# A change to a kernel

A Trainium2 kernel in Tile. Each change is traced through the code before it is run; then its result is given, and at the end why.

## The inputs

From the reference program:

~~~python
D_MODEL = 2048
BATCH = 1
SEQ = 256
DEPTH = 2
N_MIXERS = 3
ROPE_THETA = 500000.0
ROPE_FRACTION = 4
Q_BLOCK = 128
NORM_EPS = 1e-6
ADA_CHUNKS = 6
FFN_HIDDEN = -(-8 * D_MODEL // (3 * 256)) * 256
DA_HEADS = D_MODEL // 128
DA_QK_DIM = 64
DA_V_DIM = 2 * DA_QK_DIM
DA_Q_COLS = DA_HEADS * 2 * DA_QK_DIM
DA_IN = 2 * DA_Q_COLS + DA_HEADS * DA_V_DIM
SSD_INNER = 2 * D_MODEL
SSD_HEAD_DIM = 64
SSD_HEADS = SSD_INNER // SSD_HEAD_DIM
SSD_GROUPS = 8
SSD_HPG = SSD_HEADS // SSD_GROUPS
SSD_STATE = 128
SSD_CONV = 4
SSD_CHUNK = 128
SSD_CONV_DIM = SSD_INNER + 2 * SSD_GROUPS * SSD_STATE
SSD_IN = SSD_INNER + SSD_CONV_DIM + SSD_HEADS
SA_HEADS = D_MODEL // 128
SA_KV_HEADS = 4
SA_HEAD_DIM = 128
SA_REP = SA_HEADS // SA_KV_HEADS
IDX_HEADS = 16
IDX_DIM = 64
TOPK_MAX = 256
SA_IN = SA_HEADS * SA_HEAD_DIM + 2 * SA_KV_HEADS * SA_HEAD_DIM + IDX_HEADS * IDX_DIM + IDX_DIM + IDX_HEADS
kernel_name = 'hybrid_diffattn_ssd_dsa_block'
~~~

The reference program's inputs, by name, type and shape:

~~~text
x: float32 [1, 256, 2048]
c: float32 [1, 2048]
positions: int32 [1, 256]
norm1_g: float32 [2, 2048]
norm2_g: float32 [2, 2048]
ada_w: float32 [2, 2048, 12288]
ada_b: float32 [2, 12288]
ffn_w_gate_up: float32 [2, 2048, 11264]
ffn_w_down: float32 [2, 5632, 2048]
da_w_in: float32 [1, 2048, 6144]
da_w_out: float32 [1, 2048, 2048]
da_q_norm_g: float32 [1, 64]
da_k_norm_g: float32 [1, 64]
da_lambda_q1: float32 [1, 64]
da_lambda_k1: float32 [1, 64]
da_lambda_q2: float32 [1, 64]
da_lambda_k2: float32 [1, 64]
da_subln_g: float32 [1, 128]
ssd_w_in: float32 [1, 2048, 10304]
ssd_conv_w: float32 [1, 4, 6144]
ssd_conv_b: float32 [1, 6144]
ssd_dt_bias: float32 [1, 64]
ssd_a_log: float32 [1, 64]
ssd_d_skip: float32 [1, 64]
ssd_norm_g: float32 [1, 4096]
ssd_w_out: float32 [1, 4096, 2048]
sa_w_in: float32 [0, 2048, 4176]
sa_w_out: float32 [0, 2048, 2048]
sa_q_norm_g: float32 [0, 128]
sa_k_norm_g: float32 [0, 128]
sa_idx_k_norm_g: float32 [0, 64]
~~~

## The kernel

This version passes the check below. Parts that the changes do not touch are left out, as marked.

~~~python
import math
from collections import deque
from contextlib import ExitStack
import concourse.bass as bass
import concourse.tile as tile
from concourse import mybir
from concourse.bass_isa import ReduceOp
from concourse.masks import make_identity
from concourse._compat import with_exitstack
F32 = mybir.dt.float32
F32R = mybir.dt.float32r
BF16 = mybir.dt.bfloat16
I32 = mybir.dt.int32
U16 = mybir.dt.uint16
AF = mybir.ActivationFunctionType
ALU = mybir.AluOpType
AX = mybir.AxisListType
PSUM = bass.MemoryType.PSUM
D = 2048
T = 256
F = 5632
EPS = 1e-6
NEG = -1.0e30
INV_FREQ = [1.0, 0.1939227432012558, 0.03760603070259094, 0.007292664609849453,
            0.0014142135623842478, 0.00027424818836152554, 5.3182957344688475e-05,
            1.0313385246263351e-05]
LAMBDA_INIT = 0.8 - 0.6 * math.exp(-0.3 * 0)
RAW_BUFS = 7
W_BUFS = 4
RIPE = 1
LOADS_AHEAD = 6
PACE = 4
N_EARLY = 6
EPI = 3
TURNED = 7
A_BUFS = 9
BLOCK_PAIRS = (1, 4)
ADA_UNITS = 140
METER = 10000.0
DA_RATE = 0.9
FFN_RATES = ((0.7, 0.66), (1.0, 0.5))
SSD_CHUNKS = [(512 * i, 512) for i in range(17)] + [(8704, 384), (9088, 384), (9472, 384), (9856, 448)]
def chunks_of(n, width=512):
    return [(i, width) for i in range(0, n, width)]
def unit_blocks(w, rows, chunks):
    import numpy as np
    k = w.shape[0]
    parts = []
    for col, n in chunks:
        b = w[:, col:col + n].reshape(k // rows, rows // 128, 128, n)
        parts.append(np.ascontiguousarray(b.transpose(0, 2, 1, 3)).reshape(-1))
    return np.concatenate(parts)
class Units:
    def __init__(self, flat, k, rows, chunks, offset=0):
        self.flat, self.k, self.rows = flat, k, rows
        self.at = {}
        for col, n in chunks:
            self.at[col] = (offset, n)
            offset += k * n
        self.end = offset
    def unit(self, row, col, n):
        o, width = self.at[col]
        assert n == width and row % self.rows == 0
        a = self.rows // 128
        return bass.AP(tensor=self.flat.tensor, offset=self.flat.offset + o + row * n,
                       ap=[[a * n, 128], [n, a], [1, n]])
def two_pi_parts():
    r = 2.0 * math.pi
    c1 = math.floor(r * 512.0) / 512.0
    r -= c1
    c2 = math.floor(r * 2.0 ** 21) / 2.0 ** 21
    r -= c2
    c3 = math.floor(r * 2.0 ** 33) / 2.0 ** 33
    return c1, c2, c3, r - c3
@with_exitstack
def block_kernel(ctx: ExitStack, tc: tile.TileContext, x, x_t, columns_in, ssd_columns, da_columns, c, ada_w,
                 ffn_gu, ffn_dn, da_in, da_out,
                 ssd_in, dt_bias, a_log, d_skip, ssd_out, out, upto="all"):
    nc = tc.nc
    ada_head = Units(ada_w, D, 512, chunks_of(512, 256))
    ada_first = Units(ada_w, D, 256, [(512 * i, 512) for i in range(1, 8)], ada_head.end)
    ada_rows, o = {}, ada_first.end
    for l in range(2):
        for v in range(2 - 2 * l, 6):
            ada_rows[l, v] = Units(ada_w, D, 128, chunks_of(D, 1024), o)
            o = ada_rows[l, v].end
    ffn_gu = [Units(ffn_gu, D, 256, chunks_of(2 * F), l * 2 * D * F) for l in range(2)]
    ffn_dn = [Units(ffn_dn, F, 256, chunks_of(D), l * D * F) for l in range(2)]
    da_in, da_out = Units(da_in, D, 256, chunks_of(3 * D)), Units(da_out, D, 256, chunks_of(D))
    ssd_in, ssd_out = Units(ssd_in, D, 256, SSD_CHUNKS), Units(ssd_out, 2 * D, 256, chunks_of(D))
    pe, act, dve, pool, sp = nc.tensor, nc.scalar, nc.vector, nc.gpsimd, nc.sync
    load = {"pe": 0.0, "dve": 0.0, "dma": 0.0}
    class Metered:
        def __init__(self, engine, key, cost):
            self.engine, self.key, self.cost = engine, key, cost
        def __getattr__(self, name):
            fn = getattr(self.engine, name)
            def issue(dst, *a, **k):
                load[self.key] += self.cost(dst, a, k)
                return fn(dst, *a, **k)
            return issue
    def columns(ap):
        n = 1
        for d in ap.shape[1:]:
            n *= d
        return n
    pe = Metered(pe, "pe", lambda d, a, k: columns(d) * (0.42 if a and a[0].dtype == F32R else 0.84) + 3)
    dve = Metered(dve, "dve", lambda d, a, k: columns(d) * 1.04 + 65)
    const = ctx.enter_context(tc.tile_pool(name="const", bufs=1))
    rawp = ctx.enter_context(tc.tile_pool(name="rawp", bufs=RAW_BUFS))
    wp = ctx.enter_context(tc.tile_pool(name="wp", bufs=W_BUFS))
    actp = ctx.enter_context(tc.tile_pool(name="actp", bufs=4))
    rowp = ctx.enter_context(tc.tile_pool(name="rowp", bufs=1))
    t2 = ctx.enter_context(tc.tile_pool(name="t2", bufs=4))
    sm = ctx.enter_context(tc.tile_pool(name="sm", bufs=16))
    psum = ctx.enter_context(tc.tile_pool(name="psum", bufs=4, space=PSUM))
    ctx.enter_context(tc.manual_schedule())
    def bank(tag):
        return psum.tile([128, 512], F32, tag=tag, name=tag, bufs={"mm": 4, "wk": 3, "po": 1}[tag])
    def tmp(name="tmp"):
        return t2.tile([128, 512], F32, tag="t2", name=name)
    def small(n, name="sm"):
        return sm.tile([128, 8], F32, tag="sm", name=name)[:, :n]
    def bcast(ap1, n):
        return bass.AP(tensor=ap1.tensor, offset=ap1.offset, ap=[[0, 128], [1, n]])
    fifo = deque()
    lagging = []
    waiting = {"u": 0, "a": 0}
    limit = {"u": W_BUFS, "a": 4}
    jobs = deque()
    ripe = deque()
    ada = {"rate": 0.0, "acc": 0.0}
    free = {"wk": 3, "po": 1, "epi": EPI, "e0": 3, "e1": 1, "on": 1}
    def take(what, n=1):
        while free[what] < n:
            yield
        free[what] -= n
    def give(what, n=1):
        free[what] += n
    active = []
    apart = []
    pending = deque()
    gap = {"n": 0}
    hurry = []
    def step_all():
        for gs in (active, apart):
            for g in list(gs):
                if next(g, StopIteration) is StopIteration:
                    gs.remove(g)
        gap["n"] -= 1
        if pending and gap["n"] <= 0 and pending[0][0]():
            _, g, n = pending.popleft()
            gap["n"] = n
            if next(g, StopIteration) is not StopIteration:
                active.append(g)
    def room():
        if not ada.get("metered"):
            return True
        if max(load["dve"] + 1200.0 * len(ripe), load["dma"]) > load["pe"] + ada["metered"]:
            return False
        return True
    def tick():
# ... lines 163 to 167 left out
        for k in ("dve", "dma"):
            load[k] = max(load[k], load["pe"] - 4000.0)
        while ada["acc"] >= 1.0 and len(jobs) > ada.get("floor", 0) and room():
            jobs.popleft()()
            ada["acc"] -= 1.0
# ... lines 173 to 175 left out
    def flush_jobs(left=0):
        while len(jobs) > left:
            jobs.popleft()()
            while ripe:
                ripe.popleft()[1]()
        while ripe:
            ripe.popleft()[1]()
    def flush_steps():
        while active or pending:
            step_all()
    def step_until(gen):
        while gen in active:
            step_all()
    def pop():
        kind, fn = fifo.popleft()
        if kind == "c":
            fn()
            return
        if waiting["u"] <= 1:
            low_parts()
        done = fn()
        waiting[kind] -= 1 if done is None else done
        if kind == "u":
            tick()
    def flush():
        low_parts()
        while fifo:
            pop()
    def call(fn):
        fifo.append(("c", fn))
    def split_unit(w, row, col, n, p=wp, at=slice(0, 2)):
        raw = rawp.tile([128, 2, 512], F32, tag="raw", name="raw")
        load["dma"] += 730.0 * (at.stop - at.start)
        sp.dma_start(raw[:, at, :n], w.unit(row, col, n)[:, at, :])
        wh = p.tile([128, 2, 512], F32R, tag="wh", name="wh", bufs=W_BUFS)
        wl = p.tile([128, 2, 512], F32R, tag="wl", name="wl", bufs=W_BUFS)
        act.copy(wh[:, at, :n], raw[:, at, :n])
        low_parts()
        lagging.append(lambda: dve.tensor_tensor(wl[:, at, :n], raw[:, at, :n], wh[:, at, :n].bitcast(F32),
                                                 op=ALU.subtract))
        return wh, wl
    def low_parts():
        while lagging:
            lagging.pop(0)()
    def push_unit(w, row, col, n, mm, at=slice(0, 2)):
        while waiting["u"] >= limit["u"]:
            pop()
        u = split_unit(w, row, col, n, at=at)
        waiting["u"] += 1
        fifo.append(("u", lambda: mm(u)))
    def push_raw(w, row, col, fn, ring, n=512):
        while waiting["a"] >= limit["a"]:
            pop()
        raw = ring.tile([128, 1024 // n, n], F32, tag="araw", name="araw", bufs=A_BUFS)
        load["dma"] += 1460.0
        sp.dma_start(raw, w.unit(row, col, n))
        waiting["a"] += 1
        fifo.append(("a", lambda: fn(raw)))
    def products(ps, hl, half, w, n, first, last, tiles=(0, 1)):
        h, l = hl
        wh, wl = w
        for a in tiles:
            k = 2 * half + a
            pe.matmul(ps[:, :n], h[:, k, :], wh[:, a, :n], start=first and a == tiles[0], stop=False)
            pe.matmul(ps[:, :n], h[:, k, :], wl[:, a, :n], start=False, stop=False)
            pe.matmul(ps[:, :n], l[:, k, :], wh[:, a, :n], start=False, stop=last and a == tiles[-1])
    def feature_products(bk, hl, half, w, n, first, last):
        h, l = hl
        wh, wl = w
        for a in range(2):
            k = 2 * half + a
            for v, m in ((wh, h), (wh, l), (wl, h)):
                for f in range(n // 128):
                    o = (f % 2) * 256
                    pe.matmul(bk()[f // 2][:, o:o + 256], v[:, a, f * 128:(f + 1) * 128],
                              m[:, k, :], start=first and a == 0 and v is wh and m is h and f % 2 == 0,
                              stop=last and a == 1 and v is wl, skip_group_check=True)
    class Block:
        def __init__(self, w, row, c1, c2, ring):
            self.g, self.u = (self.load(w, row, c) for c in (c1, c2))
            self.ring = ring
        def load(self, w, row, col):
            raw = rawp.tile([128, 2, 512], F32, tag="raw", name="raw")
            load["dma"] += 1460.0
            sp.dma_start(raw, w.unit(row, col, 512))
            return raw
        def sums(self, n):
            t = self.ring.tile([128, 2, 512], F32, tag="sums", name="sums")
            g, u = self.g, self.u
            if n == 0:
                self.a = t
                dve.tensor_tensor(t[:, 0, :], g[:, 0, :], u[:, 0, :], op=ALU.add)
                dve.tensor_tensor(t[:, 1, :], u[:, 0, :], u[:, 1, :], op=ALU.add)
            else:
                self.b = t
                dve.tensor_tensor(t[:, 0, :], self.a[:, 0, :], u[:, 1, :], op=ALU.add)
                dve.tensor_tensor(t[:, 1, :], t[:, 0, :], g[:, 1, :], op=ALU.add)
        def push(self, fns):
            for raw, at, fn in zip((self.g, self.u, self.a, self.b), (0, 1, 0, 0), fns):
# ... lines 275 to 277 left out
                wh = wp.tile([128, 2, 512], F32R, tag="wh", name="wh", bufs=W_BUFS)
                wl = wp.tile([128, 2, 512], F32R, tag="wl", name="wl", bufs=W_BUFS)
# ... lines 280 to 286 left out
        def __init__(self, tags=("mm", "mm")):
            self.tags = tags
            self.b = None
        def __call__(self):
            if self.b is None:
                self.b = [bank(t) for t in self.tags]
            return self.b
    tail = []
    def push_features(bk, hq, w, row, col, n, first, last):
        def run(u, half):
            feature_products(bk, hq(), half, u, n, first and half == 0, last and half == 1)
        for half in range(2):
            push_unit(w, row + half * 256, col, n, lambda u, half=half: run(u, half))
    def push_k4(bk, hq, w, row, col, n, first, last, keep=False, between=None):
        def run(u, half):
            def block(b):
                products(bk()[b], hq()[b], half, u, n, first and half == 0, last and half == 1)
            if keep:
                tail.append(block)
                return 0
            for b in range(2):
                block(b)
                if hurry and b == 0:
                    step_all()
            return 1
# ... lines 312 to 317 left out
    def act_tiles():
        return (actp.tile([128, 4, 256], F32R, tag="ah", name="ah"),
                actp.tile([128, 4, 256], F32R, tag="al", name="al"))
    def blocks(hl):
        return [tuple(t[:, :, b * 128:(b + 1) * 128] for t in hl) for b in range(2)]
    def split_act(parts):
        h, l = act_tiles()
        for at, src in parts:
            act.copy(at(h), src)
            dve.tensor_tensor(at(l), src, at(h).bitcast(F32), op=ALU.subtract)
        return blocks((h, l))
    def halfwords(src, p):
        h = p.tile([128, 2, 512], U16, tag="halfwords", name="halfwords", bufs=4)
        act.copy(h, src.bitcast(U16).rearrange("p (f e) -> p e f", e=2))
        return h
    def turn(h, p):
        t = p.tile([128, 8, 128], U16, tag="turned", name="turned", bufs=4)
        sp.dma_start_transpose(t, h.rearrange("p e f -> p (e f)"))
        return t
    def words(dst, t):
        act.copy(dst.bitcast(U16).rearrange("p k (t e) -> p k t e", e=2),
                 t.rearrange("p (e k) t -> p k t e", e=2))
    ident = const.tile([128, 128], F32, name="ident")
    make_identity(nc, ident)
    cols = const.tile([128, 209], F32, name="cols")
# ... lines 343 to 345 left out
    cT = const.tile([128, 16], F32, name="cT")
    act.activation(cT, cols[:, 0:16], AF.Silu)
    xt = [const.tile([128, D], F32, name=f"x_{b}") for b in range(2)]
    xq = [[xt[b][:, q * 512:(q + 1) * 512] for q in range(4)] for b in range(2)]
    ones = const.tile([128, 1], F32, name="ones")
    dve.memset(ones, 1.0)
    neghalf = const.tile([128, 16], F32, name="neghalf")
# ... lines 353 to 356 left out
    subc = const.tile([128, 1], F32, name="subc")
    def rstd_of(ss, n, count, name, v=None):
        v = small(n, name) if v is None else v
        pool.tensor_scalar(v, ss, 1.0 / count, EPS, op0=ALU.mult, op1=ALU.add)
        pool.tensor_tensor(v, v, neghalf[:, :n], op=ALU.pow)
        return v
    sums4 = const.tile([128, 16], F32, name="sums4")
    ssq = [[sums4[:, 8 * l + 4 * b:8 * l + 4 * b + 4] for b in range(2)] for l in range(2)]
    def square_sum(src, dst):
        j = tmp("junk")
        act.activation(j, src, AF.Square, accum_out=dst)
    mods = {}
    c_rows = [rowp.tile([128, 1024], F32, tag=f"crow{i}", name=f"crow{i}") for i in range(2)]
# ... lines 370 to 374 left out
    def keep_warm(n):
        for _ in range(n):
            pe.matmul(idle[:, 0:128], ident, ident, start=True, stop=True)
    keep_warm(8)
    def copy_c_rows():
        for i, ps in enumerate(turned_c):
            act.copy(c_rows[i // 2][:, (i % 2) * 512:(i % 2 + 1) * 512], ps)
    part1 = const.tile([128, 8], F32, name="part1")
    def dot_job(layer, vec, finish, halves=(0, 1)):
        st = {}
        def unit(hf, j, i):
            def run():
                if not (i or j):
                    st[hf] = finish(hf)
                raw = rawp.tile([128, 2, 512], F32, tag="raw", name="raw")
# ... lines 390 to 392 left out
                def use():
                    t, done = st[hf]
                    dst = (part1 if i else t)[:, j:j + 1]
                    dve.scalar_tensor_tensor(rv, rv, 1.0, c_rows[i], op0=ALU.mult, op1=ALU.mult, accum_out=dst)
                    if i and j == 7:
                        dve.tensor_tensor(t, t, part1, op=ALU.add)
                        done()
# ... lines 400 to 406 left out
    def fin_column(nm, key, bias, g=None):
        whole = mods[nm, key] = const.tile([128, 16], F32, name=f"{nm}{key}")
        def begin(hf):
            sl = slice(8 * hf, 8 * hf + 8)
            t = whole[:, sl]
            def done():
                dve.tensor_tensor(t, t, bias[:, sl], op=ALU.add)
                if g is not None:
                    dve.scalar_tensor_tensor(t, t, 1.0, g[:, sl], op0=ALU.add, op1=ALU.mult)
                known.add((nm, key, hf))
            return t, done
        return begin
    gate_cols = const.tile([128, 32], F32, name="gate_cols")
    pool.memset(gate_cols, 0.0)
    gate_dram = tc.dram_tile([2, 8, 128], F32, name="gate_row")
    def fin_gate(key):
        n = ("m0", "f0", "m1", "f1").index(key)
        def begin(hf):
            t = gate_cols[:, 8 * hf:8 * hf + 8]
            def steps():
# ... lines 427 to 439 left out
                if ("G", key) not in mods:
                    mods["G", key] = rowp.tile([128, D], F32, tag="gate", name="gate")
# ... lines 442 to 446 left out
    def start(gen):
        if next(gen, StopIteration) is not StopIteration:
            active.append(gen)
        return gen
    class Norm:
        def __init__(self, par, S, Tm):
            self.par, self.S, self.Tm = par, S, Tm
            self.ps, self.r = {}, {}
            self.h, self.whole = {}, {}
        def rstd(self, b):
            s = small(1, "ssum")
            dve.tensor_reduce(s, ssq[self.par][b], axis=AX.X, op=ALU.add)
            self.r[b] = rstd_of(s, 1, D, "rstd")
        def scaled(self, b, q, on_dve=False):
            xn = tmp("xn")
            if on_dve:
                dve.tensor_scalar(xn, xq[b][q], self.r[b], None, op0=ALU.mult)
            else:
                act.mul(xn, xq[b][q], self.r[b])
            return xn
        def transposes(self, b, q, xn, tag="wk"):
            ps = bank(tag)
            for i in range(4):
                pe.transpose(ps[:, i * 128:(i + 1) * 128], xn[:, i * 128:(i + 1) * 128], ident)
            self.ps[b, q] = ps
# ... lines 472 to 491 left out
            def low():
                for a in range(2):
                    k2 = slice(2 * a, 2 * a + 2)
                    dve.tensor_tensor(l[:, k2, :], hm3[:, k2, :], h[:, k2, :].bitcast(F32), op=ALU.subtract)
# ... lines 496 to 498 left out
        def push_q(self, q, w, col, n, bk, features=False, between=None, qs=range(4)):
            if features:
                push_features(bk, lambda: self.whole[q], w, q * 512, col, n, q == qs[0], q == qs[-1])
            else:
                push_k4(bk, lambda: self.h[q], w, q * 512, col, n, q == qs[0], q == qs[-1], between=between)
        def push(self, w, col, n, bk, features=False, after=None, qs=range(4)):
            for q in qs:
                self.push_q(q, w, col, n, bk, features, qs=qs)
                if after and q == 1:
                    call(after)
    def ahead_unit(end, i):
        w, col, n = end["next"]
        end.setdefault("xs", []).append(split_unit(w, i * 256, col, n, end["xp"]))
    def cross(end, norm, w, col, n, bk, leave):
        resid, xs = end["resid"], end["xs"]
        def first(b, q, halves=(0, 1)):
            for i in halves:
                products(bk()[b], norm.h[q][b], i, xs[2 * q + i], n, q == 0 and i == 0, False)
# ... lines 517 to 526 left out
        tail[-1](1)
        waiting["u"] -= len(tail)
        tail.clear()
        norm.finish(0, 0)
# ... lines 531 to 536 left out
        def scale():
            xn[0] = norm.scaled(1, 0, True)
            xn[1] = norm.scaled(1, 1)
# ... lines 540 to 566 left out
    def cross_half(end, norm, w, col, n, bk, leave, ncol, nbk, collect):
        resid, xs = end["resid"], end["xs"]
        def first(b, q, halves=(0, 1)):
            for i in halves:
                products(bk()[b], norm.h[q][b], i, xs[2 * q + i], n, q == 0 and i == 0, q == 1 and i == 1)
# ... lines 572 to 581 left out
        tail[-1](1)
        waiting["u"] -= len(tail)
        tail.clear()
        norm.finish(0, 0)
# ... lines 586 to 590 left out
        def scale():
            xn[0] = norm.scaled(1, 0, True)
            xn[1] = norm.scaled(1, 1)
# ... lines 594 to 609 left out
    def late_norm(norm, key):
        while not all((v, key, 1) in known for v in "ST"):
# ... lines 612 to 615 left out
        for i, (b, q) in enumerate(parts):
# ... lines 617 to 622 left out
            give("wk")
    def residual(ps, b, ch, gate, par, final=False):
        t = tmp("res")
        dve.tensor_tensor(t, ps, gate[:, ch * 512:(ch + 1) * 512], op=ALU.mult)
        dve.tensor_tensor(xq[b][ch], xq[b][ch], t, op=ALU.add)
        if final:
            q = sp if ch == 3 else pool
            q.dma_start(out[0, b * 128:(b + 1) * 128, ch * 512:(ch + 1) * 512], xq[b][ch])
        else:
            square_sum(xq[b][ch], ssq[par][b][:, ch:ch + 1])
    def residuals(bk, ch, key, par, final=False, blocks=(0, 1)):
        while ("G", key, ch // 2) not in known:
            step_all()
        for b in blocks:
            residual(bk()[b], b, ch, mods["G", key], par, final)
    ph = ExitStack()
    dc = ph.enter_context(tc.tile_pool(name="dc", bufs=1))
    op_ = ph.enter_context(tc.tile_pool(name="op", bufs=8))
    pha, phs = ExitStack(), ExitStack()
    first = phs.enter_context(tc.tile_pool(name="first", bufs=1))
    held = {}
    def open_dp():
        phs.close()
        held["dp"] = pha.enter_context(tc.tile_pool(name="dp", bufs=1))
    cT32 = first.tile([128, 512], F32, name="cT32").rearrange("p (k m) -> p k m", m=32)
    dve.tensor_copy(cT32, cT[:, :, None].to_broadcast([128, 16, 32]))
    da_cols = dc.tile([128, 36], F32, name="da_cols")
# ... lines 650 to 652 left out
    lv = first.tile([128, 4, 64], F32, name="lv")
    def small_loads():
        sp.dma_start(da_cols, da_columns[:, 0:36])
        sp.dma_start(lv, da_columns[:, 36:292].rearrange("p (i d) -> p i d", i=4))
    ls = dc.tile([128, 2], F32, name="ls")
    def rotary_tables():
        posf = dc.tile([128, 18], F32, name="posf")[:, 0:2]
        dve.tensor_copy(posf, posi)
        ang = dc.tile([128, 2, 8], F32, name="ang")
# ... lines 662 to 669 left out
        for name, off in (("sin", 0.0), ("cos", 0.25)):
            t = dc.tile([128, 2, 8], F32, name=name)
            kk = dc.tile([128, 2, 8], F32, name=name + "k")
            kh = dc.tile([128, 2, 8], F32, name=name + "h")
# ... lines 674 to 699 left out
        for nm, sc in (("q", 0.125), ("k", 1.0)):
            gb, gc = gbs[nm], gcol[nm]
            A = dc.tile([128, 2, 16], F32, name=f"A{nm}")
            Bt = dc.tile([128, 2, 16], F32, name=f"B{nm}")
# ... lines 704 to 717 left out
    nlam = dc.tile([128, 1], F32, name="nlam")
    negm = dc.tile([128, 128], BF16, name="negm")
# ... lines 720 to 722 left out
    identb = dc.tile([128, 128], BF16, name="identb")
    S0 = const.tile([128, 16], F32, name="S0")
    T0 = const.tile([128, 16], F32, name="T0")
    norm_a = Norm(0, S0, T0)
    granules = [(0,), (1,)] + [(2 * g, 2 * g + 1) for g in range(1, 8)]
    last_granule = len(granules) - 1
    def push_mods(g, item):
        st = {}
        nk = len(granules[g])
        sl = slice(granules[g][0], granules[g][0] + nk)
        def products_of(tiles):
            for k, w in tiles:
                t = k % 4
                pe.matmul(st["ps"][32 * t:32 * t + 32, :256 * nk], cT32[:, k, :], w, start=(k < 4), stop=(k >= 12),
                          tile_position=(0, 32 * t), skip_group_check=True)
# ... lines 738 to 752 left out
        def finish():
            ps2 = bank("wk")
            for i in range(2 * nk):
                pe.transpose(ps2[:, i * 128:(i + 1) * 128], st["sb"][:, i * 128:(i + 1) * 128], ident)
            if g == 0:
                keep_warm(5)
            ts = small(2 * nk, "ada")
            dve.tensor_reduce(ts, ps2[:, :256 * nk].rearrange("p (i t m) -> p i t m", i=2 * nk, t=4)[:, :, :, 0],
                              axis=AX.X, op=ALU.add)
            dve.tensor_tensor(T0[:, sl], ts[:, 0:nk], b_cols[0, 0][:, sl], op=ALU.add)
            dve.tensor_tensor(S0[:, sl], ts[:, nk:2 * nk], b_cols[0, 1][:, sl], op=ALU.add)
            dve.scalar_tensor_tensor(S0[:, sl], S0[:, sl], 1.0, n1c[0][:, sl], op0=ALU.add, op1=ALU.mult)
# ... lines 765 to 771 left out
    def x_feature(k):
        return xt[k // 8][:, (k % 8) * 256:(k % 8 + 1) * 256]
    def x_quarter(q):
        return xt[q // 2][:, (q % 2) * 1024:(q % 2 + 1) * 1024]
    def token_sums():
        acc = held["sums"] = tmp("xsum")
        for q in range(4):
            sq = [op_.tile([128, 4, 128], F32, tag=("oh", "ol")[a], name=f"xsq{a}").rearrange("p a n -> p (a n)")
                  for a in range(2)]
            for a in range(2):
                act.activation(sq[a], x_quarter(q)[:, a * 512:(a + 1) * 512], AF.Square)
                if q or a:
                    dve.tensor_tensor(acc, acc if q else sq[0], sq[a], op=ALU.add)
    def token_rstd():
        ps = bank("wk")
        for b in range(2):
            for a in range(2):
                o = a * 256 + b * 128
                pe.matmul(ps[:, b:b + 1], held["sums"][:, o:o + 128], ones, start=a == 0, stop=a == 1)
        ss, r = small(2, "ss0"), small(2, "r0")
        dve.tensor_scalar(ss, ps[:, 0:2], 1.0 / D, EPS, op0=ALU.mult, op1=ALU.add)
        pool.tensor_tensor(r, ss, neghalf[:, :2], op=ALU.pow)
        held["r"] = tmp("rbc")[:, :256]
        dve.tensor_copy(held["r"].rearrange("p (b m) -> p b m", b=2), r[:, :, None].to_broadcast([128, 2, 128]))
    def scale_tokens():
        ps = held["rps"] = bank("wk")
        for b in range(2):
            o = slice(b * 128, b * 128 + 128)
            pe.matmul(ps[:, o], held["r"][:, o], ident, start=True, stop=True)
        scale_tiles(0, 1)
    def scale_tiles(k, n):
        v = x_quarter(k // 4)[:, (k % 4) * 256:(k % 4 + n) * 256].rearrange("p (k t) -> p k t", k=n)
        dve.tensor_tensor(v, v, held["rps"][:, None, 0:256].to_broadcast([128, n, 256]), op=ALU.mult)
    def norm_granule(g):
        nk, k0 = len(granules[g]), granules[g][0]
        q, o = k0 // 4, slice(k0 % 4, k0 % 4 + nk)
        if q not in norm_a.whole:
# ... lines 809 to 825 left out
    def epilogue(nm, dst, n, src):
# ... lines 827 to 835 left out
        for b in range(2):
            ss = small(8, "qss")
            dve.tensor_reduce(ss, sqs[b].rearrange("p (g d) -> p g d", d=64), axis=AX.X, op=ALU.add)
            if nm == "q":
                rs.append(rstd_of(ss, 8, 64, "rq", dc.tile([128, 8], F32, name=f"rq{n}_{b}")))
# ... lines 841 to 852 left out
        for b in range(2):
            rt = held["dp"].tile([128, 8, 16], F32, tag="rt", name="rt", bufs=2)
# ... lines 855 to 876 left out
    def complete(n, src, in_psum):
        hg, i = keys[n]
        nm = ("q", "k", "v")[i]
        def ahead():
            return hg >= 2 and (begun, ended)[i == 2][hg - 2] < 3
        if in_psum and n in (6, 7):
            tg = ("oh", "ol")[n % 2]
            tiles = [op_.tile([128, 4, 128], F32, tag=tg, name=f"late{tg}").rearrange("p a n -> p (a n)")
# ... lines 885 to 888 left out
        elif in_psum:
            while ahead():
                step_all()
            if i < 2:
                tiles = []
                for b in range(2):
                    t = held["dp"].tile([128, 512], F32, tag="qn", name="qn", bufs=2)
# ... lines 896 to 898 left out
        def steps(src=src):
            while ahead():
                yield
            if i == 2:
                v = held["dp"].tile([128, 2, 512], F32, tag="v", name="v", bufs=2)
                for b in range(2):
                    act.copy(v[:, b, :], src[b])
                ready[n] = v
            else:
                dst = held["dp"].tile([128, 4, 256], F32, tag=f"{nm}T", name=f"{nm}T", bufs=2)
                yield from epilogue(nm, dst, n, src)
# ... lines 910 to 915 left out
    def attend(hg, qb, heads):
        qT, kT = ready[index[hg, 0]], ready[index[hg, 1]]
        begun[hg] += 1
        nk, nh = (qb + 1) * 128, len(heads)
        yield from take("wk", 2)
        sc = [bank("wk"), bank("wk")]
# ... lines 922 to 938 left out
        for cc in range(2):
# ... lines 940 to 942 left out
            ex = held["dp"].tile([128, 512], F32, tag=f"e{cc}", name=f"e{cc}", bufs=(3, 1)[cc])
# ... lines 944 to 1005 left out
        on = held["dp"].tile([128, 512], F32, tag="on", name="on", bufs=1)
# ... lines 1007 to 1017 left out
        oh = op_.tile([128, 4, 128], F32R, tag="oh", name="oh")
        ol = op_.tile([128, 4, 128], F32R, tag="ol", name="ol")
# ... lines 1020 to 1029 left out
    def push_early(n, g):
# ... lines 1031 to 1033 left out
        tiles = tuple(k % 2 for k in granules[g])
# ... lines 1035 to 1039 left out
        def run(u):
            for b in range(2):
                products(bk()[b], norm_a.h[q][b], half, u, 512, not more, not keep, tiles)
            if g == last_granule:
                collect()
        push_unit(wi, k0 // 2 * 256, i * D + hg * 512, 512, run, slice(tiles[0], tiles[-1] + 1))
        def collect():
            new = n not in part
            if new:
                tg = ("oh", "ol")[n % 2]
                part[n] = [op_.tile([128, 4, 128], F32, tag=tg, name=f"part{tg}")
# ... lines 1051 to 1075 left out
    at = {"p": 0}
    finishes, done = [], []
    def normed(g):
        norm_granule(g)
        done.append(g)
    def item(i, g):
# ... lines 1082 to 1108 left out
        if i == first:
# ... lines 1110 to 1112 left out
            lead = 2 if g == 1 else 0
            span.update({"from": at["p"] - lead, "to": at["p"] + 8 - lead, "n": len(todo)})
        while todo and len(todo) * (span["to"] - span["from"]) > span["n"] * (span["to"] - at["p"]):
            push_early(*todo.popleft())
    for g in range(last_granule + 1):
# ... lines 1118 to 1122 left out
    call(lambda: ada.update(rate=0.0, acc=0.0))
    for k in range(max(2, len(todo))):
        if k == 1:
            for fn in (finishes[last_granule], low_parts, lambda: norm_granule(last_granule)):
# ... lines 1127 to 1133 left out
    def load_x():
        for b in range(2):
            sp.dma_start(xt[b], x[0, b * 128:(b + 1) * 128, :])
# ... lines 1137 to 1142 left out
        call(lambda n=n, bk=bk: complete(n, bk(), True))
# ... lines 1144 to 1157 left out
    for ch in (2, 3):
        for g in range(4):
            if (ch, g) == (3, 0):
                pha.close()
                phx = ExitStack()
                end["xp"] = phx.enter_context(tc.tile_pool(name="xp0", bufs=1))
# ... lines 1164 to 1168 left out
    def leave_da():
        phx.close()
        ph.close()
    def dump(end):
        flush()
        for b in range(2):
            for t in tail:
                t(b)
            end["resid"](b)
        end["leave"]()
        for b in range(2):
            sp.dma_start(out[0, b * 128:(b + 1) * 128, :], xt[b])
# ... lines 1181 to 1184 left out
    def ffn(layer, end, first_jobs, final):
# ... lines 1186 to 1190 left out
        def enter():
            end["leave"]()
            if layer == 0:
                ssd_consts()
            st["low"] = low.enter_context(tc.tile_pool(name=f"low{layer}", bufs=1))
            st["top"] = top.enter_context(tc.tile_pool(name=f"top{layer}", bufs=1))
            if final:
                st["ring"] = top.enter_context(tc.tile_pool(name="ring", bufs=2))
            first_jobs()
            ada.update(rate=FFN_RATES[layer][0], metered=0, floor=0)
        aT = {}
        def slot(i, name, dtype=F32):
            return st["top" if i < 5 or i == 10 else "low"].tile([128, 4, 256], dtype, tag=f"slot{i}", name=name)
        def halves(t):
            return [t.rearrange("p a n -> p (a n)")[:, b * 512:(b + 1) * 512] for b in range(2)]
        part = {}
        def keep(i, bk):
            part[i] = halves(slot(i, f"part{i}"))
            for b in range(2):
                act.copy(part[i][b], bk()[b])
        def gate_done(bk, sg, i=None):
            for b in range(2):
                t = tmp("sg")
                if i is None:
                    act.activation(t, bk()[b], AF.Silu)
                else:
                    dve.tensor_tensor(t, bk()[b], part[i][b], op=ALU.add)
                    act.activation(t, t, AF.Silu)
                sg.append(t)
        def up_done(j, bk, sg, i=None):
            for b in range(2):
                u = bk()[b]
                if i is not None:
                    dve.tensor_tensor(part[i][b], u, part[i][b], op=ALU.add)
                    u = part[i][b]
                dve.tensor_tensor(sg[b], sg[b], u, op=ALU.mult)
            apart.append(turned_back(j, sg))
# ... lines 1228 to 1247 left out
        def split(j):
            hl[j] = split_act([(lambda t, a=a: t[:, 2 * a:2 * a + 2, :], aT[j][:, 2 * a:2 * a + 2, :])
                               for a in range(2)])
        forms = {}
        def token_forms(i):
            pair = BLOCK_PAIRS[i]
            if i < 2:
                if i == 0:
                    st["forms"] = rowp.tile([128, D], F32R, tag="gate", name="forms").rearrange("p (i n) -> p i n", i=2)
                both = st["forms"][:, i]
            else:
                both = slot(9, "forms9", F32R).rearrange("p a n -> p (a n)")
            fh, fl = (both[:, 512 * v:512 * v + 512].rearrange("p (f t) -> p f t", f=4) for v in range(2))
            h, l = norm.whole[pair // 2]
            k = slice(2 * (pair % 2), 2 * (pair % 2) + 2)
            a = tmp("a").rearrange("p (k t) -> p k t", k=2)
            dve.tensor_tensor(a, h[:, k, :].bitcast(F32), l[:, k, :].bitcast(F32), op=ALU.add)
            yield
            a11, a21, a12, a22 = (a[:, m, b * 128:(b + 1) * 128] for m in range(2) for b in range(2))
            f = tmp("f").rearrange("p (f t) -> p f t", f=4)
            dve.tensor_tensor(f[:, 0, :], a21, a22, op=ALU.subtract)
            dve.tensor_tensor(f[:, 1, :], f[:, 0, :], a11, op=ALU.subtract)
            dve.tensor_tensor(f[:, 2, :], f[:, 1, :], a12, op=ALU.add)
            dve.tensor_tensor(f[:, 3, :], a11, a21, op=ALU.subtract)
            yield
            act.copy(fh, f)
            yield
            dve.tensor_tensor(fl, f, fh.bitcast(F32), op=ALU.subtract)
            forms[pair] = [(fh[:, n, :], fl[:, n, :]) for n in range(4)]
        def seven(j):
            sets = [("mm",) * 4, ("wk", "wk", "wk", "po")]
            plain, mixed = Banks(sets[j % 2 == 0]), Banks(sets[j % 2])
            place = {1: (mixed, 0), 2: (plain, 0), 3: (plain, 2), 4: (plain, 1), 5: (mixed, 1), 6: (mixed, 2),
                     7: (mixed, 3), 8: (plain, 3)}
            npl, nmx = 2 * (8 - len(BLOCK_PAIRS)), len(BLOCK_PAIRS)
            total = {n: nmx * (n != 8) + npl * (n in (2, 3, 4, 8)) for n in place}
            used = dict.fromkeys(place, 0)
            def product(n, hl, wh, wl):
                bk, i = place[n]
                ps = bk()[i]
                h, l = hl
                first = not used[n]
                used[n] += 1
                pe.matmul(ps, h, wh, start=first, stop=False)
                pe.matmul(ps, h, wl, start=False, stop=False)
                pe.matmul(ps, l, wh, start=False, stop=used[n] == total[n])
            def token(pair, b, a):
                return tuple(t[:, 2 * (pair % 2) + a, b * 128:(b + 1) * 128] for t in norm.whole[pair // 2])
            def normal(pair, up, u):
                for b in range(2):
                    for a in range(2):
                        product((2, 4, 3, 8)[2 * up + b], token(pair, b, a), u[0][:, a, :], u[1][:, a, :])
            def mixed_products(pair, items, u):
                for n, form, a in items:
                    hl = forms[pair][form] if isinstance(form, int) else token(pair, *form)
                    product(n, hl, u[0][:, a, :], u[1][:, a, :])
            e = []
            def gather():
                m = mixed()
                e.extend(tmp("e") for _ in range(4))
                act.copy(e[0], m[0])
                dve.tensor_tensor(e[1], m[2], e[0], op=ALU.add)
                dve.tensor_tensor(e[2], m[3], e[1], op=ALU.add)
                yield
                dve.tensor_tensor(e[3], m[1], e[2], op=ALU.subtract)
                dve.tensor_tensor(e[1], m[1], e[1], op=ALU.subtract)
            def close():
                p = plain()
                for b in range(2):
                    dve.tensor_tensor(e[2 * b], p[b], e[2 * b], op=ALU.add)
                    act.activation(e[2 * b], e[2 * b], AF.Silu)
                for b in range(2):
                    dve.tensor_tensor(e[1 + 2 * b], p[2 + b], e[1 + 2 * b], op=ALU.add)
                    dve.tensor_tensor(e[2 * b], e[2 * b], e[1 + 2 * b], op=ALU.mult)
                apart.append(turned_back(j, [e[0], e[2]]))
            block = None
            for pair in range(8):
                row = pair * 256
                if pair in BLOCK_PAIRS:
                    block.push([lambda u, pair=pair, items=items: mixed_products(pair, items, u)
                                for items in (((1, (0, 0), 0), (2, (0, 1), 1)), ((3, 2, 1),),
                                              ((5, 0, 0), (7, 3, 1)), ((6, 1, 0), (4, (1, 1), 1)))])
                    if pair == BLOCK_PAIRS[-1]:
                        call(lambda: start(gather()))
                else:
                    if pair + 1 in BLOCK_PAIRS:
                        block = Block(wgu, row + 256, j * 512, F + j * 512, st["ring"])
                    for up in range(2):
                        push_unit(wgu, row, up * F + j * 512, 512,
                                  lambda u, pair=pair, up=up: normal(pair, up, u))
                        if pair + 1 in BLOCK_PAIRS:
                            block.sums(up)
                if pair == 3 and j == 10:
                    call(lambda: split(0))
            call(close)
        lead = [(j, v) for j in range(5) for v in (0, 1)] + [(5, 1)]
        late = late_norm(norm, key)
        bks = [Banks() for _ in lead]
        for i, (j, v) in enumerate(lead):
            col = v * F + j * 512
            if i == 0:
                cross_half(end, norm, wgu, 0, 512, bks[0], enter, F, bks[1], lambda: keep(0, bks[0]))
                call(lambda: active.append(late))
            elif i > 1:
                norm.push(wgu, col, 512, bks[i], qs=(0, 1))
            if i:
                call(lambda i=i: keep(i, bks[i]))
        bk = Banks()
        for q in (0, 1):
            norm.push_q(q, wgu, 5 * 512, 512, bk)
        def known_all():
            low_parts()
            while jobs and not all((v, key, 1) in known for v in "ST"):
                if not [g for g in active if g is not late]:
                    flush_jobs(len(jobs) - 1)
                step_all()
            step_until(late)
        call(known_all)
        for q in (2, 3):
            norm.push_q(q, wgu, 5 * 512, 512, bk)
        sg = []
        call(lambda bk=bk, sg=sg: gate_done(bk, sg))
        call(lambda: ada.update(rate=FFN_RATES[layer][1]))
        for i, (j, v) in [(10, (5, 1))] + list(enumerate(lead))[:10]:
            bk = Banks()
            norm.push(wgu, v * F + j * 512, 512, bk, qs=(2, 3))
            if v == 0:
                sg = []
                call(lambda bk=bk, sg=sg, i=i: gate_done(bk, sg, i))
            else:
                call(lambda j=j, bk=bk, sg=sg, i=i: up_done(j, bk, sg, i))
                if final and 1 <= j <= len(BLOCK_PAIRS):
                    call(lambda j=j: start(token_forms(j - 1)))
        call(lambda: ada.update(rate=len(jobs) / 70))
        for j in range(6, 11):
            if final:
                seven(j)
                continue
            sg = []
            bk = Banks()
            norm.push(wgu, j * 512, 512, bk)
            call(lambda bk=bk, sg=sg: gate_done(bk, sg))
            bk = Banks()
            norm.push(wgu, F + j * 512, 512, bk, after=(lambda: split(0)) if j == 10 else None)
            call(lambda j=j, bk=bk, sg=sg: up_done(j, bk, sg))
            if layer == 0 and j in (6, 8):
                call(ssd_load if j == 6 else ssd_finish)
        nxt = {"next": (ssd_in, 9856, 448)}
        def down():
            flush_jobs()
            dot_job(layer, 5, fin_gate(key))
            ada["rate"] = 34 / 72
        def free_top():
            top.close()
            if not final:
                phx = ExitStack()
                nxt["xp"] = phx.enter_context(tc.tile_pool(name=f"xp{layer + 1}", bufs=1))
                nxt["leave"] = lambda: (phx.close(), low.close())
        call(down)
        bks = [Banks(t) for t in (("mm", "mm"), ("mm", "mm"), ("wk", "wk"), ("wk", "po"))]
        order = [(j, ch) for j in range(9) for ch in range(4)]
        order += [(j, ch) for j in (9, 10) for ch in range(3)] + [(9, 3), (10, 3)]
        for j, ch in order:
            if (j, ch) == (0, 2):
                call(flush_steps)
            if not final and (j, ch) in ((9, 0), (9, 1), (9, 2), (10, 0)):
                ahead_unit(nxt, ch if j == 9 else 3)
            push_k4(bks[ch], lambda j=j: hl[j], wdn, j * 512, ch * 512, 512, j == 0, j == 10, j >= 9 and ch == 3)
            if ch == 0 and j < 10:
                call(lambda j=j: split(j + 1))
            if (j, ch) == (6, 0):
                call(free_top)
            if j == 10 and ch < 3:
                if ch == 0:
                    call(flush_jobs)
                call(lambda ch=ch: residuals(bks[ch], ch, key, 0, final))
        nxt["resid"] = lambda b: residuals(bks[3], 3, key, 0, final, blocks=(b,))
        if final:
            flush()
            for b in range(2):
                for t in tail:
                    t(b)
                nxt["resid"](b)
            low.close()
        return nxt
    H = {}
    def ssd_consts():
        const2 = ctx.enter_context(tc.tile_pool(name="const2", bufs=1))
        for nm, n in (("cw0", 96), ("cw1", 96), ("cb", 80), ("dsk", 64), ("aneg", 64), ("dtb", 64)):
            H[nm] = const2.tile([128, n], F32, name=nm)
    def ssd_load():
        for nm, o, n in (("cw0", 0, 96), ("cw1", 96, 96), ("cb", 192, 80)):
            act.dma_start(H[nm], ssd_columns[:, o:o + n])
        for nm, v in (("dsk", d_skip), ("aneg", a_log), ("dtb", dt_bias)):
            act.dma_start(H[nm], bcast(v[0], 64))
    def ssd_finish():
        act.activation(H["aneg"], H["aneg"], AF.Exp)
        dve.tensor_scalar(H["aneg"], H["aneg"], -1.0, None, op0=ALU.mult)
    def jobs0():
        dot_job(1, 0, fin_column("T", "m1", b_cols[1, 0]))
        dot_job(1, 1, fin_column("S", "m1", b_cols[1, 1], n1c[1]))
        for i in range(2):
            dot_job(1, 3 + i, fins1[i], halves=(0,))
    def jobs1():
        for i in range(2):
            dot_job(1, 3 + i, fins1[i], halves=(1,))
    fins1 = [fin_column("T", "f1", b_cols[1, 3]), fin_column("S", "f1", b_cols[1, 4], n2c[1])]
    end = ffn(0, end, jobs0, False)
    if upto == "ffn0":
        dump(end)
        return
    ph, phd, phb, phq = [ExitStack() for _ in range(4)]
    S = {}
    norm = Norm(0, mods["S", "m1"], mods["T", "m1"])
    acd = tc.dram_tile([64, 256], F32, name="acd")
    def enter():
        end["leave"]()
        S["y0"] = ph.enter_context(tc.tile_pool(name="y0", bufs=1))
        sd = phd.enter_context(tc.tile_pool(name="sd", bufs=1, side="right"))
        S["cb"] = sd.tile([128, 8, 384], F32, name="cb")
        for nm in ("dt", "acum"):
            S[nm] = sd.tile([128, 2, 64], F32, name=nm)
        for nm in ("toend", "eac1"):
            S[nm] = sd.tile([128, 64], F32, name=nm)
        S["gp"] = phd.enter_context(tc.tile_pool(name="gp", bufs=1, side="right"))
        bp = S["bp"] = phb.enter_context(tc.tile_pool(name="bp", bufs=1, side="right"))
        S["all1"] = bp.tile([128, 128], F32, name="all1")
        pool.memset(S["all1"], 1.0)
        tri = S["tri"] = bp.tile([128, 128], F32, name="tri")
        pool.memset(tri, 1.0)
        pool.affine_select(out=tri, in_=tri, pattern=[[1, 128]], compare_op=ALU.is_ge, fill=0.0,
                           base=0, channel_multiplier=-1)
        S["bc"] = bp.tile([128, 16, 256], F32, name="bc")
        dot_job(1, 2, fin_gate("m1"))
        ada.update(rate=0.0)
    def tap(j, ct):
        t = H[f"cw{j // 2}"]
        i = (j % 2) * 48 + ct
        return t[:, i:i + 1]
    def conv_tile(src, d, ct):
        act.activation(d, src, AF.Identity, bias=H["cb"][:, ct:ct + 1], scale=tap(3, ct))
        for j in range(3):
            m = 3 - j
            dve.scalar_tensor_tensor(d[:, m:], src[:, :256 - m], tap(j, ct), d[:, m:], op0=ALU.mult, op1=ALU.add)
    def conv_features(banks, n, dst, cts):
        for k in range(n):
            conv_tile(banks[k // 2][:, (k % 2) * 256:(k % 2) * 256 + 256], dst[:, k, :], cts + k)
            yield
        act.activation(dst, dst, AF.Silu)
        yield
# ... lines 1498 to 1501 left out
        def transposes(p):
            ps = bank("wk")
            for i in range(min(2, n - p)):
                for b in range(2):
                    pe.transpose(ps[:, i * 256 + b * 128:i * 256 + (b + 1) * 128],
                                 dst[:, p + i, b * 128:(b + 1) * 128], ident)
            return ps
# ... lines 1509 to 1521 left out
    def step_sizes(ps):
        bp, dt, acum = S["bp"], S["dt"], S["acum"]
        xr, e, z, z2, s = [bp.tile([128, 2, 64], F32, name=f"dt_{i}") for i in range(5)]
# ... lines 1525 to 1564 left out
        at = bp.tile([64, 256], F32, name="at")
# ... lines 1566 to 1569 left out
    def state_products():
# ... lines 1571 to 1584 left out
        S["y1"] = ph.enter_context(tc.tile_pool(name="y1", bufs=1))
        S["gq"] = phq.enter_context(tc.tile_pool(name="gq", bufs=1, side="right"))
        load_decay(0)
        yield
    def hb(ap):
        return ap[:, :, None].to_broadcast([128, 8, 64])
    def h3(ap):
        return ap.rearrange("p (h d) -> p h d", d=64)
# ... lines 1593 to 1613 left out
    def x_steps(g, banks):
        gp, h0 = S["gp"], 8 * g
        xc = gp.tile([128, 4, 256], F32, tag="xc", name="xc")
# ... lines 1617 to 1620 left out
        for b in range(2):
# ... lines 1622 to 1626 left out
            if b == 0:
                while g and ("done", g - 1) not in S:
                    yield
                xdt = S["xdt", g] = gp.tile([128, 2, 512], F32, tag="xdt", name="xdt")
                xsd = S["xsd", g] = gp.tile([128, 2, 512], F32, tag="xsd", name="xsd")
# ... lines 1632 to 1634 left out
    def load_decay(g):
        abc = S["abc", g] = S["gq"].tile([128, 8, 256], F32, tag="abc", name="abc")
        pool.dma_start(abc, bass.AP(tensor=acd.tensor, offset=acd.offset + 8 * g * 256,
                                    ap=[[0, 128], [256, 8], [1, 256]]))
    def y_steps(g, banks):
# ... lines 1640 to 1642 left out
        sz = S["gq"].tile([128, 2, 512], F32, tag="sz", name="sz")
# ... lines 1644 to 1654 left out
        def masked(b):
            cbd = cb[:, g, 0:128] if b == 0 else cb[:, g, 256:384]
            dve.tensor_tensor(dec[b], dec[b], cbd[:, None, :].to_broadcast([128, 8, 128]), op=ALU.mult)
        def intra(b):
            py = bank("wk")
            for h in range(8):
                pe.matmul(py[:, h * 64:(h + 1) * 64], dec[b][:, h, :], xdt[:, b, h * 64:(h + 1) * 64],
                          start=True, stop=True)
            return py
# ... lines 1664 to 1724 left out
    def y_turned(g):
        if ("yT", g) not in S:
            S["yT", g] = S["y0" if g < 4 else "y1"].tile([128, 2, 4, 128], F32, name=f"yT{g}")
        return S["yT", g]
    def half_tiles(t):
        return t.rearrange("p k t -> p (k t)").bitcast(U16).rearrange("p (j t) -> p j t", t=128)
    def y_words(g):
        for b in range(2):
            w = tmp("yw").rearrange("p (k t) -> p k t", k=4)
            yT = S["yT", g][:, b]
            words(w, half_tiles(yT))
            dve.tensor_tensor(yT, w, H["cb"][:, 48 + 4 * g:52 + 4 * g, None].to_broadcast([128, 4, 128]), op=ALU.mult)
# ... lines 1737 to 1752 left out
                def then():
                    yield from last
                    yield from state_products()
# ... lines 1756 to 1760 left out
    def split(cp, g):
        if g == 7 and cp == 0:
            flush_steps()
        if cp == 0:
            y_words(g)
        hl[cp, g] = split_act([(lambda t, b=b: t[:, :, b * 128:(b + 1) * 128], S["yT", g][:, b]) for b in range(2)])
    call(lambda: ada.update(rate=len(jobs) / ADA_UNITS))
    for g in range(8):
        bk = Banks()
        norm.push(wi, 4096 + g * 512, 512, bk, g >= TURNED)
        def take_x(g=g, bk=bk):
            if g:
                step_until(xg[g - 1])
            xg[g] = start(x_steps(g, bk()))
# ... lines 1775 to 1777 left out
        def take_z(g=g, bk=bk):
            yg[g] = start(y_steps(g, bk()))
# ... lines 1780 to 1782 left out
    def free_work():
        phq.close()
        phd.close()
        phx = ExitStack()
        nxt["xp"] = phx.enter_context(tc.tile_pool(name="xp_s", bufs=1))
        nxt["leave"] = lambda: (phx.close(), ph.close())
# ... lines 1789 to 1819 left out
_INS = ['x', 'x_t', 'columns', 'ssd_columns', 'da_columns', 'c', 'ada_w', 'ffn_w_gate_up', 'ffn_w_down',
        'da_w_in', 'da_w_out', 'ssd_w_in', 'ssd_dt_bias', 'ssd_a_log', 'ssd_d_skip', 'ssd_w_out']
def kernel(**inputs):
# ... lines 1823 to 1843 left out
    def as_columns(v):
        return _np.asarray(v).reshape(-1, 128).T
# ... lines 1846 to 1855 left out
    ins["da_columns"] = _np.concatenate(
        [pos.view(_np.float32)] + [_np.tile(g[None, :16], (128, 1)) for g in qk] +
        [_np.tile(g, 2)[:, None] for g in qk] + [_np.tile(v[None], (128, 1)) for v in lam], axis=1)
    ins["ssd_columns"] = _np.concatenate([as_columns(inputs[k]) for k in ("ssd_conv_w", "ssd_conv_b", "ssd_norm_g")],
                                         axis=1)
    for name in _INS:
# ... lines 1862 to 1864 left out
        args.append(nc.dram_tensor(f"in_{name}", a.shape, mybir.dt.from_np(a.dtype), kind="ExternalInput").ap())
    o = nc.dram_tensor("out_0", (1, T, D), F32, kind="ExternalOutput").ap()
# ... lines 1867 to 1871 left out
~~~

## The check

Each version is built for the chip and then run in the instruction-level simulator with its race detector on. The run must end, and the outputs must be finite and agree with the reference within bounds. A version can fail by a data race, a semaphore race, a deadlock, NaN or inf, wrong values, a read of memory that it has not written, or a refusal by the build. The simulator fills memory that was never written with NaN and refuses most reads of bytes that still belong to an earlier tile. Tile gives a tile its slot at its first write; tiles of one tag take their slots in the order in which the code first writes them, while other ready work may be reordered; a deadlock over slots is found when the kernel is built.

## Change 1, to the kernel above

~~~diff
--- before.py
+++ after.py
@@ -34,7 +34,7 @@
 EPI = 3
 TURNED = 7
 A_BUFS = 9
-BLOCK_PAIRS = (1, 4)
+BLOCK_PAIRS = (1, 3, 5)
 ADA_UNITS = 140
 METER = 10000.0
 DA_RATE = 0.9
@@ -1376,8 +1376,8 @@
                 call(lambda bk=bk, sg=sg, i=i: gate_done(bk, sg, i))
             else:
                 call(lambda j=j, bk=bk, sg=sg, i=i: up_done(j, bk, sg, i))
-                if final and 1 <= j <= len(BLOCK_PAIRS):
-                    call(lambda j=j: start(token_forms(j - 1)))
+                if final and j in (1, 2, 4) and j <= 2 * len(BLOCK_PAIRS) - 2:
+                    call(lambda j=j: start(token_forms(j // 2 if j > 1 else 0)))
         call(lambda: ada.update(rate=len(jobs) / 70))
         for j in range(6, 11):
             if final:
~~~

### Trace

1. The diff.
 - `BLOCK_PAIRS = (1, 3, 5)`: three row pairs take the seven-product form. It touches `forms`, the `ring` tag `sums`, the `raw` tiles, PSUM totals, and tag `slot9` through the `else` of `token_forms`.
 - The guard becomes `j in (1, 2, 4) and j <= 2 * len(BLOCK_PAIRS) - 2`, with argument `j // 2 if j > 1 else 0`. It sets when each form is built.

2. Guard by hand. The bound is 4, so j=1 gives i=0 (pair 1), j=2 gives i=1 (pair 3), j=4 gives i=2 (pair 5). Each index is built once, none above 2. The `gate` tile splits as `i n` with i=2, n=1024, so i=0 and 1 fill it and i=2 takes the other branch.

3. Form operands for pair 5. `both = slot(9, "forms9", F32R)` flattens to 1024 columns: `fh` is 0:512, `fl` is 512:1024. The source is `norm.whole[2]`, k = 2:4. `step_until(late)` runs in `known_all`, before this call. ScalarE writes `fh` and VectorE writes `fl`, both in SBUF, with rows and shapes as for i=0.

4. Does `slot9` still hold something? `lead[9]` is (4,1), so `keep(9, ...)` puts part[9] there. Its last readers are in `up_done(4, ..., 9)`: the add into `part[i][b]` and the product into `sg[b]`. The new call follows exactly that `up_done` in `fifo`, so all readers are issued before `fh` is first written. A start at j=3 would have preceded them; j=4 does not.

5. Could a later tile of `slot9` block on the forms? The forms are read until pair 5 of `seven(10)`. The slot choice for `aT` is in `turned_back`, which is left out. The printed `slot` puts 0 to 4 and 10 in `top`, and `top` closes at (6, 0), right after `split(7)`; so `aT[8..10]` must lie in the five low slots. `up_done(5)` comes first, when only slot 10 has been freed. This is consistent with `aT[10]` being the user of slot 9, after `close` of j=10, but no printed line settles it.

6. PSUM accumulation. `npl` = 2·5 = 10, `nmx` = 3. Each block gives one product to each of 1 to 7: (1,2), (3), (5,7), (6,4). Normal pairs give 2 to each of 2, 3, 4, 8 over five pairs. Totals are 3 for 1, 5, 6, 7; 13 for 2, 3, 4; and 10 for 8. They equal the calls, so `stop` falls on the last matmul. Each product has a whole bank and one `start`, so no clear of the bits, as the Trainium skill's PSUM page describes it, hits a neighbouring group.

7. Is `gather` done before `close`? It is called after pair 5; pairs 6 and 7 add four units before `close`, against six formerly. After its first `next`, it needs one more. The stepping lines in `tick` are left out, but `token_forms` relies on the same stepping. Four ticks suffice if each steps once.

8. Bank reuse. For j=6 mixed is four `mm` and plain is three `wk` plus `po`; for j=7 they swap. Plain of j=7 begins after j=6's `close`, hence after `gather`. Mixed of j=7 begins at pair 1, after `close` has issued its plain reads. No wait points backwards.

9. Ring of `sums`, two slots. Block 1 fills a and b at pair 0; they are converted at pair 1's push. At pair 2, `push_unit` calls `split_unit`, whose `low_parts()` issues the lagging subtractions before `block.sums(0)` overwrites a. `sums(1)` follows the second unit. The nearer spacing, one normal pair instead of two, leaves the same order. Pair 4 repeats it, and the last block is pair 5. Part of `push` is left out.

10. Raw tiles: one Block (2) plus two normal units, as at pair 0; `block` is pushed before the next Block is constructed. The peak does not rise.

11. `split(0)` at j=10, pair 3: it wants the oldest of four `actp` slots, `whole[0]`, last read at pairs 0 and 1. Pair 3 is now a block, but the call still follows it in `fifo`; pair 5 reads `whole[2]`, untouched.

12. Temporaries. From gather to close four `e` tiles fill `t2`; that window shrinks from six units to four. From `close` to the next gather grows from 14 units to 18, more time for `turned_back`. At j=4, `sg` twice, `a` and `f` make four, as at j=2.

13. Weighing: arithmetic, banks and rings close. The riskiest access is the first write of `forms9`, closed by its call standing after `up_done(4)`; the remaining doubt is the hidden slot of `aT`. A pass is the likelier outcome; a slot deadlock would be the failure.

Verdict before the run: it passes the check (chance of passing: 84 in 100).

### Result

The version passed the check. It also gave the right result on a Trainium2 chip.

## Why change 1 passed

A near version deadlocked:

~~~text
DeadlockException: Deadlock detected!
Tile forms9_18596 (needed by I-18636, InstTensorCopy from kernel.py::1273) is waiting for a slot of tag 'slot9' of pool 'low1' (bufs=1); all of that tag's slots are held by part9_17559.
If the tiles on a line above must be live at the same time, raise bufs= for their tag or give some of them another tag.
  line 1867, in kernel: with tile.TileContext(nc) as tc:
~~~

From that version to this one:

~~~diff
--- before.py
+++ after.py
@@ -1377,6 +1377,6 @@
             else:
                 call(lambda j=j, bk=bk, sg=sg, i=i: up_done(j, bk, sg, i))
-                if final and 1 <= j <= len(BLOCK_PAIRS):
-                    call(lambda j=j: start(token_forms(j - 1)))
+                if final and j in (1, 2, 4) and j <= 2 * len(BLOCK_PAIRS) - 2:
+                    call(lambda j=j: start(token_forms(j // 2 if j > 1 else 0)))
         call(lambda: ada.update(rate=len(jobs) / 70))
         for j in range(6, 11):
~~~

The riskiest new access is the third form tile. With three pairs, `token_forms(2)` takes the `else` branch, `slot(9, "forms9", F32R)`, a tag with one slot in pool `low1`. `lead[9]` is `(4, 1)`, so `keep(9, bks[9])` has already put `part9` there. Its last readers are the additions and products of `up_done(4, ..., 9)`.

The near version kept `1 <= j <= len(BLOCK_PAIRS)` and `token_forms(j - 1)`, so i=2 started behind `up_done(3)`. Its stepped `act.copy(fh, f)` came up before the readers for j=4 had been issued. The message shows this: `forms9`, needed by an InstTensorCopy, waits for `slot9`, held by `part9`. That the missing readers are those of `up_done(4)` is likely; the message names only the holder.

The new guard gives j=1, 2, 4 and i=0, 1, 2, so the call for i=2 stands in `fifo` after `up_done(4)`, and every printed reader of `part9` is issued before `fh` is first written. The rule rests on the message, the check's text and the manual order: a tile takes its slot at its first write, and with one slot the earlier tile's readers must not depend on work that the manual order puts behind that write. In the kernel before the change i was only 0 or 1, so `forms9` was never made.

The trace in hindsight. The forecast was right. Step 4 decided it: it found `part9` in the same slot, named `up_done(4, ..., 9)` as the last reader, and said that a start at j=3 "would have preceded them", which is the near version's deadlock. Recounted and right: totals 3, 13 and 10, four units against six after the gather, 18 against 14 before it. Steps 5, 7, 9 and 12 leaned on left-out lines of `turned_back`, `tick` and `push`. The build and run settle, for this version, that later users of `slot9` do not deadlock and that `gather` ends before `close` needs its sums. The slots `aT` uses remain unprinted.

To carry over. When a count grows so that a loop index reaches a branch with a single-slot tag, find the tile already in that slot and check that its last reader is issued before the new tile's first write.
